# Loading the mixer norm gain for both layers during setup, swapping it between layers on GpSimd, and reordering the first loads and casts of the projection stage

A Trainium2 kernel in raw Bass, reviewed for correctness before it was run.

## The reference

~~~python
import math
import jax, jax.numpy as jnp
from jax import lax
import numpy as np
D_MODEL = 1024
BATCH = 1
SEQ = 1024
DEPTH = 2
DEC_BATCH = 8
DEC_SEQ = 1
PAST_LEN = 8192
PAGE_SIZE = 128
D_MIX = D_MODEL
S5_WIDTH = D_MIX // 4
S5_GROUP = 16
S5_GROUPS = S5_WIDTH // S5_GROUP
S5_STATE = 64
S5_DT_MIN = 1e-3
S5_DT_MAX = 1e-1
MLA_HEADS = 8
MLA_NOPE = 64
MLA_ROPE = 32
MLA_V = 64
MLA_WIDTH = MLA_HEADS * MLA_V
MLA_Q_LORA = D_MODEL // 4
MLA_KV_LORA = D_MODEL // 8
MLA_SCALE = (MLA_NOPE + MLA_ROPE) ** -0.5
ROPE_THETA = 10000.0
GLA_HEADS = 4
GLA_WIDTH = D_MIX - S5_WIDTH - MLA_WIDTH
GLA_DV = GLA_WIDTH // GLA_HEADS
GLA_DK = GLA_DV // 2
GLA_GATE_RANK = 16
GLA_GATE_NORM = 16.0
GLA_CHUNK = 64
D_FF = 11 * D_MODEL // 4
CONV_W = 3
QBLOCK = 128
RMS_EPS = 1e-6
NEG_INF = -1e30
IN_SPLITS = (S5_WIDTH, MLA_Q_LORA, MLA_KV_LORA, MLA_ROPE, GLA_HEADS * GLA_DK, GLA_HEADS * GLA_DK, GLA_WIDTH, GLA_GATE_RANK, GLA_WIDTH)
D_IN = sum(IN_SPLITS)
kernel_name = 'hymba_style_s5_mla_gla_convglu_step'
def _rmsnorm(x, g):
    x32 = x.astype(jnp.float32)
    y = x32 * lax.rsqrt(jnp.mean(x32 * x32, axis=-1, keepdims=True) + RMS_EPS)
    return (y * g.astype(jnp.float32)).astype(x.dtype)
def _rope(x, pos):
    half = MLA_ROPE // 2
    inv = ROPE_THETA ** (-jnp.arange(half, dtype=jnp.float32) / half)
    ang = pos.astype(jnp.float32)[:, None] * inv[None, :]
    cos = jnp.cos(ang)[None, :, None, :]
    sin = jnp.sin(ang)[None, :, None, :]
    x32 = x.astype(jnp.float32)
    x1, x2 = x32[..., :half], x32[..., half:]
    return jnp.concatenate([x1 * cos - x2 * sin, x1 * sin + x2 * cos], axis=-1).astype(x.dtype)
def _s5_combine(e1, e2):
    a1, b1 = e1
    a2, b2 = e2
    return a1 * a2, a2 * b1 + b2
def _s5_mixer(u, h0, a_re, a_im, log_dt, b_re, b_im, c_re, c_im, d, w_glu, b_glu):
    bsz, s = u.shape[:2]
    u32 = u.astype(jnp.float32).reshape(bsz, s, S5_GROUPS, S5_GROUP)
    lam = lax.complex(a_re.astype(jnp.float32), a_im.astype(jnp.float32))
    dt = jnp.exp(log_dt.astype(jnp.float32))[:, None]
    a_bar = jnp.exp(lam * dt)
    b_c = lax.complex(b_re.astype(jnp.float32), b_im.astype(jnp.float32))
    b_bar = ((a_bar - 1.0) / lam)[..., None] * b_c
    bu = jnp.einsum('bsgc,gpc->bsgp', u32.astype(jnp.complex64), b_bar)
    bu = bu.at[:, 0].add(a_bar[None] * h0)
    a_seq = jnp.broadcast_to(a_bar, bu.shape)
    _, h = lax.associative_scan(_s5_combine, (a_seq, bu), axis=1)
    c_c = lax.complex(c_re.astype(jnp.float32), c_im.astype(jnp.float32))
    y = jnp.real(jnp.einsum('bsgp,gcp->bsgc', h, c_c)) + d.astype(jnp.float32).reshape(S5_GROUPS, S5_GROUP) * u32
    y = jax.nn.gelu(y.reshape(bsz, s, S5_WIDTH))
    out = y * jax.nn.sigmoid(y @ w_glu.astype(jnp.float32) + b_glu.astype(jnp.float32))
    return out.astype(u.dtype), h[:, -1]
def _attn_block(q_lat, q_pe, q_pos, ckv, kpe, k_pos):
    s = (jnp.einsum('bqhl,bkl->bhqk', q_lat, ckv, preferred_element_type=jnp.float32)
         + jnp.einsum('bqhr,bkr->bhqk', q_pe, kpe, preferred_element_type=jnp.float32))
    mask = (k_pos[None, :] <= q_pos[:, None])[None, None]
    s = jnp.where(mask, s * MLA_SCALE, NEG_INF)
    p = jax.nn.softmax(s, axis=-1).astype(ckv.dtype)
    return jnp.einsum('bhqk,bkl->bqhl', p, ckv)
def _mla_attend(q_lat, q_pe, q_pos, ckv, kpe, k_pos):
    bsz, sq, h, l = q_lat.shape
    if sq > QBLOCK and sq % QBLOCK == 0:
        nb = sq // QBLOCK
        qb = q_lat.reshape(bsz, nb, QBLOCK, h, l).swapaxes(0, 1)
        pb = q_pe.reshape(bsz, nb, QBLOCK, h, MLA_ROPE).swapaxes(0, 1)
        posb = q_pos.reshape(nb, QBLOCK)
        out = lax.map(lambda a: _attn_block(a[0], a[1], a[2], ckv, kpe, k_pos), (qb, pb, posb))
        return out.swapaxes(0, 1).reshape(bsz, sq, h, l)
    return _attn_block(q_lat, q_pe, q_pos, ckv, kpe, k_pos)
def _mla_mixer(cq, ckv_raw, kpe_raw, pos, past, q_norm_g, w_qb, kv_norm_g, w_uk, w_uv):
    bsz, s = cq.shape[:2]
    q = (_rmsnorm(cq, q_norm_g) @ w_qb).reshape(bsz, s, MLA_HEADS, MLA_NOPE + MLA_ROPE)
    q_lat = jnp.einsum('bshn,lhn->bshl', q[..., :MLA_NOPE], w_uk)
    q_pe = _rope(q[..., MLA_NOPE:], pos)
    ckv = _rmsnorm(ckv_raw, kv_norm_g)
    kpe = _rope(kpe_raw[:, :, None, :], pos)[:, :, 0]
    if past is None:
        keys_ckv, keys_kpe, k_pos = ckv, kpe, pos
    else:
        past_ckv, past_kpe, past_pos = past
        keys_ckv = jnp.concatenate([past_ckv.astype(ckv.dtype), ckv], axis=1)
        keys_kpe = jnp.concatenate([past_kpe.astype(kpe.dtype), kpe], axis=1)
        k_pos = jnp.concatenate([past_pos, pos])
    o_lat = _mla_attend(q_lat, q_pe, pos, keys_ckv, keys_kpe, k_pos)
    o = jnp.einsum('bshl,lhv->bshv', o_lat, w_uv).reshape(bsz, s, MLA_WIDTH)
    return o, ckv, kpe
def _gla_chunked(q, k, v, logg, s0):
    bsz, s, h, dk = q.shape
    dv = v.shape[-1]
    c = math.gcd(s, GLA_CHUNK)
    n = s // c
    q = q.reshape(bsz, n, c, h, dk)
    k = k.reshape(bsz, n, c, h, dk)
    v = v.reshape(bsz, n, c, h, dv)
    b = jnp.cumsum(logg.reshape(bsz, n, c, h, dk), axis=2)
    b_last = b[:, :, -1:]
    qe = q * jnp.exp(b)
    ke = k * jnp.exp(-b)
    causal = jnp.tril(jnp.ones((c, c), dtype=bool))
    att = jnp.where(causal, jnp.einsum('bnihd,bnjhd->bnhij', qe, ke), 0.0)
    o_intra = jnp.einsum('bnhij,bnjhv->bnihv', att, v)
    u = jnp.einsum('bnjhd,bnjhv->bnhdv', k * jnp.exp(b_last - b), v)
    decay = jnp.exp(b_last[:, :, 0])
    def step(state, xs):
        dec, uc = xs
        return dec[..., None] * state + uc, state
    s_fin, s_prev = lax.scan(step, s0, (jnp.moveaxis(decay, 1, 0), jnp.moveaxis(u, 1, 0)))
    o_inter = jnp.einsum('bnihd,nbhdv->bnihv', qe, s_prev)
    return (o_intra + o_inter).reshape(bsz, s, h, dv), s_fin
def _gla_mixer(gq, gk, gv, glow, gr, s0, w_gate, b_gate, norm_g):
    bsz, s = gq.shape[:2]
    logg = jax.nn.log_sigmoid((glow @ w_gate + b_gate).astype(jnp.float32)) / GLA_GATE_NORM
    q = gq.astype(jnp.float32).reshape(bsz, s, GLA_HEADS, GLA_DK) * (GLA_DK ** -0.5)
    k = gk.astype(jnp.float32).reshape(bsz, s, GLA_HEADS, GLA_DK)
    v = gv.astype(jnp.float32).reshape(bsz, s, GLA_HEADS, GLA_DV)
    o, s_fin = _gla_chunked(q, k, v, logg.reshape(bsz, s, GLA_HEADS, GLA_DK), s0)
    o = _rmsnorm(o, norm_g.reshape(GLA_HEADS, GLA_DV)).reshape(bsz, s, GLA_WIDTH)
    out = o * jax.nn.silu(gr.astype(jnp.float32))
    return out.astype(gq.dtype), s_fin
def _conv_glu(x, buf, g, w_in, conv_w, conv_b, w_out):
    s = x.shape[1]
    hv = _rmsnorm(x, g) @ w_in
    val, gate = hv[..., :D_FF], hv[..., D_FF:]
    full = jnp.concatenate([buf.astype(gate.dtype), gate], axis=1)
    conv = conv_b + sum(conv_w[i] * full[:, i:i + s] for i in range(CONV_W))
    out = (jax.nn.gelu(conv) * val) @ w_out
    return out, full[:, -(CONV_W - 1):]
def _layer(x, pos, past, s5_h0, gla_s0, conv_buf, lw):
    h = _rmsnorm(x, lw['norm_mix_g'])
    p = h @ lw['w_in']
    cuts = np.cumsum(IN_SPLITS)[:-1].tolist()
    u_s5, cq, ckv_raw, kpe_raw, gq, gk, gv, glow, gr = jnp.split(p, cuts, axis=-1)
    o_s5, s5_h = _s5_mixer(u_s5, s5_h0, lw['s5_a_re'], lw['s5_a_im'], lw['s5_log_dt'], lw['s5_b_re'], lw['s5_b_im'],
                           lw['s5_c_re'], lw['s5_c_im'], lw['s5_d'], lw['s5_w_glu'], lw['s5_b_glu'])
    o_mla, ckv, kpe = _mla_mixer(cq, ckv_raw, kpe_raw, pos, past, lw['mla_q_norm_g'], lw['mla_w_qb'],
                                 lw['mla_kv_norm_g'], lw['mla_w_uk'], lw['mla_w_uv'])
    o_gla, gla_s = _gla_mixer(gq, gk, gv, glow, gr, gla_s0, lw['gla_w_gate'], lw['gla_b_gate'], lw['gla_norm_g'])
    mix = jnp.concatenate([o_s5, o_mla.astype(x.dtype), o_gla], axis=-1) @ lw['w_out']
    x = x + mix
    f, new_buf = _conv_glu(x, conv_buf, lw['norm_ffn_g'], lw['w_ffn_in'], lw['ffn_conv_w'], lw['ffn_conv_b'], lw['w_ffn_out'])
    x = x + f
    s5_out = jnp.stack([jnp.real(s5_h), jnp.imag(s5_h)], axis=-1)
    return x, ckv, kpe, s5_out, gla_s, new_buf
def setup_inputs(seed: int = 0) -> dict:
    key = jax.random.key(seed)
    ks = jax.random.split(key, 36)
    f32 = jnp.float32
    n_pages = PAST_LEN // PAGE_SIZE
    n_pool = (DEC_BATCH * n_pages * 5) // 4
    def nrm(i, shape, scale=1.0):
        return jax.random.normal(ks[i], shape, f32) * scale
    def gain(i, shape):
        return 1.0 + nrm(i, shape, 0.05)
    page_table = jax.random.permutation(ks[0], n_pool)[:DEC_BATCH * n_pages].reshape(DEC_BATCH, n_pages).astype(jnp.int32)
    return {
        'x_prompt': nrm(1, (BATCH, SEQ, D_MODEL)),
        'x_sample': nrm(2, (DEC_BATCH, DEC_SEQ, D_MODEL)),
        'cache_mla_ckv': nrm(3, (DEPTH, n_pool, PAGE_SIZE, MLA_KV_LORA)),
        'cache_mla_krope': nrm(4, (DEPTH, n_pool, PAGE_SIZE, MLA_ROPE)),
        'page_table': page_table,
        'state_s5': nrm(5, (DEPTH, DEC_BATCH, S5_GROUPS, S5_STATE, 2), 0.1),
        'state_gla': nrm(6, (DEPTH, DEC_BATCH, GLA_HEADS, GLA_DK, GLA_DV)),
        'state_ffn_conv': nrm(7, (DEPTH, DEC_BATCH, CONV_W - 1, D_FF)),
        'norm_mix_g': gain(8, (DEPTH, D_MODEL)),
        'w_in': nrm(9, (DEPTH, D_MODEL, D_IN), D_MODEL ** -0.5),
        's5_a_re': -0.5 + nrm(10, (DEPTH, S5_GROUPS, S5_STATE), 0.01),
        's5_a_im': math.pi * jnp.arange(S5_STATE, dtype=f32) + nrm(11, (DEPTH, S5_GROUPS, S5_STATE), 0.01),
        's5_log_dt': jax.random.uniform(ks[12], (DEPTH, S5_GROUPS), f32, math.log(S5_DT_MIN), math.log(S5_DT_MAX)),
        's5_b_re': nrm(13, (DEPTH, S5_GROUPS, S5_STATE, S5_GROUP), (2 * S5_GROUP) ** -0.5),
        's5_b_im': nrm(14, (DEPTH, S5_GROUPS, S5_STATE, S5_GROUP), (2 * S5_GROUP) ** -0.5),
        's5_c_re': nrm(15, (DEPTH, S5_GROUPS, S5_GROUP, S5_STATE), S5_STATE ** -0.5),
        's5_c_im': nrm(16, (DEPTH, S5_GROUPS, S5_GROUP, S5_STATE), S5_STATE ** -0.5),
        's5_d': nrm(17, (DEPTH, S5_WIDTH)),
        's5_w_glu': nrm(18, (DEPTH, S5_WIDTH, S5_WIDTH), S5_WIDTH ** -0.5),
        's5_b_glu': nrm(19, (DEPTH, S5_WIDTH), 0.01),
        'mla_q_norm_g': gain(20, (DEPTH, MLA_Q_LORA)),
        'mla_w_qb': nrm(21, (DEPTH, MLA_Q_LORA, MLA_HEADS * (MLA_NOPE + MLA_ROPE)), MLA_Q_LORA ** -0.5),
        'mla_kv_norm_g': gain(22, (DEPTH, MLA_KV_LORA)),
        'mla_w_uk': nrm(23, (DEPTH, MLA_KV_LORA, MLA_HEADS, MLA_NOPE), MLA_KV_LORA ** -0.5),
        'mla_w_uv': nrm(24, (DEPTH, MLA_KV_LORA, MLA_HEADS, MLA_V), MLA_KV_LORA ** -0.5),
        'gla_w_gate': nrm(25, (DEPTH, GLA_GATE_RANK, GLA_HEADS * GLA_DK), GLA_GATE_RANK ** -0.5),
        'gla_b_gate': nrm(26, (DEPTH, GLA_HEADS * GLA_DK), 0.01),
        'gla_norm_g': gain(27, (DEPTH, GLA_WIDTH)),
        'w_out': nrm(28, (DEPTH, D_MIX, D_MODEL), D_MIX ** -0.5),
        'norm_ffn_g': gain(29, (DEPTH, D_MODEL)),
        'w_ffn_in': nrm(30, (DEPTH, D_MODEL, 2 * D_FF), D_MODEL ** -0.5),
        'ffn_conv_w': nrm(31, (DEPTH, CONV_W, D_FF), CONV_W ** -0.5),
        'ffn_conv_b': nrm(32, (DEPTH, D_FF), 0.01),
        'w_ffn_out': nrm(33, (DEPTH, D_FF, D_MODEL), D_FF ** -0.5),
        'norm_final_g': gain(34, (D_MODEL,)),
    }
def reference(x_prompt, x_sample, cache_mla_ckv, cache_mla_krope, page_table, state_s5, state_gla, state_ffn_conv,
              norm_mix_g, w_in, s5_a_re, s5_a_im, s5_log_dt, s5_b_re, s5_b_im, s5_c_re, s5_c_im, s5_d, s5_w_glu, s5_b_glu,
              mla_q_norm_g, mla_w_qb, mla_kv_norm_g, mla_w_uk, mla_w_uv, gla_w_gate, gla_b_gate, gla_norm_g, w_out,
              norm_ffn_g, w_ffn_in, ffn_conv_w, ffn_conv_b, w_ffn_out, norm_final_g):
    bp, sp = x_prompt.shape[:2]
    bs, ss = x_sample.shape[:2]
    past_len = page_table.shape[1] * cache_mla_ckv.shape[2]
    pos_p = jnp.arange(sp)
    pos_s = past_len + jnp.arange(ss)
    past_pos = jnp.arange(past_len)
    xp, xd = x_prompt, x_sample
    ckv_p, kpe_p, s5_p, gla_p, conv_p = [], [], [], [], []
    ckv_s, kpe_s, s5_s, gla_s, conv_s = [], [], [], [], []
    for l in range(DEPTH):
        lw = dict(norm_mix_g=norm_mix_g[l], w_in=w_in[l], s5_a_re=s5_a_re[l], s5_a_im=s5_a_im[l], s5_log_dt=s5_log_dt[l],
                  s5_b_re=s5_b_re[l], s5_b_im=s5_b_im[l], s5_c_re=s5_c_re[l], s5_c_im=s5_c_im[l], s5_d=s5_d[l],
                  s5_w_glu=s5_w_glu[l], s5_b_glu=s5_b_glu[l], mla_q_norm_g=mla_q_norm_g[l], mla_w_qb=mla_w_qb[l],
                  mla_kv_norm_g=mla_kv_norm_g[l], mla_w_uk=mla_w_uk[l], mla_w_uv=mla_w_uv[l], gla_w_gate=gla_w_gate[l],
                  gla_b_gate=gla_b_gate[l], gla_norm_g=gla_norm_g[l], w_out=w_out[l], norm_ffn_g=norm_ffn_g[l],
                  w_ffn_in=w_ffn_in[l], ffn_conv_w=ffn_conv_w[l], ffn_conv_b=ffn_conv_b[l], w_ffn_out=w_ffn_out[l])
        xp, c1, k1, h1, g1, b1 = _layer(
            xp, pos_p, None,
            jnp.zeros((bp, S5_GROUPS, S5_STATE), jnp.complex64),
            jnp.zeros((bp, GLA_HEADS, GLA_DK, GLA_DV), jnp.float32),
            jnp.zeros((bp, CONV_W - 1, D_FF), xp.dtype), lw)
        ckv_p.append(c1.reshape(bp, sp // PAGE_SIZE, PAGE_SIZE, MLA_KV_LORA))
        kpe_p.append(k1.reshape(bp, sp // PAGE_SIZE, PAGE_SIZE, MLA_ROPE))
        s5_p.append(h1)
        gla_p.append(g1)
        conv_p.append(b1)
        past = (cache_mla_ckv[l][page_table].reshape(bs, past_len, MLA_KV_LORA),
                cache_mla_krope[l][page_table].reshape(bs, past_len, MLA_ROPE),
                past_pos)
        h0 = lax.complex(state_s5[l, ..., 0].astype(jnp.float32), state_s5[l, ..., 1].astype(jnp.float32))
        xd, c2, k2, h2, g2, b2 = _layer(xd, pos_s, past, h0, state_gla[l].astype(jnp.float32), state_ffn_conv[l], lw)
        ckv_s.append(c2)
        kpe_s.append(k2)
        s5_s.append(h2)
        gla_s.append(g2)
        conv_s.append(b2)
    y_prompt = _rmsnorm(xp, norm_final_g)
    y_sample = _rmsnorm(xd, norm_final_g)
    return (y_prompt, y_sample,
            jnp.stack(ckv_p), jnp.stack(kpe_p), jnp.stack(s5_p), jnp.stack(gla_p), jnp.stack(conv_p),
            jnp.stack(ckv_s), jnp.stack(kpe_s), jnp.stack(s5_s), jnp.stack(gla_s), jnp.stack(conv_s))
_drawn_inputs = setup_inputs
def setup_inputs(seed=0):
    import zlib
    import numpy as np
    out = dict(_drawn_inputs(seed))
    spreads = {}
    factors = {'cache_mla_ckv': 3.211,
     'cache_mla_krope': 5.81,
     's5_a_re': 15.954,
     's5_b_glu': 39.41,
     'mla_q_norm_g': 8.0,
     'gla_b_gate': 8.0,
     'ffn_conv_b': 7.254}
    for name, (base, spread) in spreads.items():
        noise = np.random.default_rng([zlib.crc32(name.encode()), seed]).standard_normal(out[name].shape)
        drawn = base * np.exp(spread * noise) if base else spread * noise
        out[name] = __import__('jax').numpy.asarray(drawn.astype(out[name].dtype))
    for name, factor in factors.items():
        out[name] = (out[name] * factor).astype(out[name].dtype)
    return out
~~~

## The kernel before

This version passed the check below.

Parts that the change does not touch are left out, as marked.

~~~python
import math
import concourse.bass as bass
from concourse import mybir
F32 = mybir.dt.float32
F32R = mybir.dt.float32r
I32 = mybir.dt.int32
U32 = mybir.dt.uint32
ALU = mybir.AluOpType
ACT = mybir.ActivationFunctionType
AX = mybir.AxisListType.X
P = 128
D_MODEL = 1024
SEQ = 1024
DEPTH = 2
SAMPLES = 8
PAST_LEN = 8192
PAGE = 128
TOKENS = SEQ + SAMPLES
NSPLIT = 3
NCOL = TOKENS // NSPLIT
KT = D_MODEL // P
S5_GROUPS, S5_CH, S5_STATE = 16, 16, 64
# ... lines 23 to 25 left out
HEADS, NOPE, ROPE, V_DIM, LATENT, Q_LORA = 8, 64, 32, 64, 128, 256
MLA_SCALE = (NOPE + ROPE) ** -0.5
GLA_HEADS, GLA_DK, GLA_DV, GLA_RANK, GLA_CHUNK = 4, 32, 64, 16, 64
GLA_NORM = 16.0
D_FF = 2816
FT = D_FF // P
EPS = 1e-6
NEG = -1e30
QT = SEQ // P
KEYS_ROW = 8
QW = P + SAMPLES
KEYS_GROUP = 4
GATHERS = PAST_LEN // (P * KEYS_ROW)
GROUPS = PAST_LEN // (P * KEYS_GROUP)
ROPE_ROW = 2 * KEYS_ROW
LAPS = GATHERS // 2
PAGES_GATHER = ROPE_ROW
ROWS_PAGE = PAGE // ROPE_ROW
C_U, C_CQ, C_CKV, C_KPE, C_GQ, C_GK, C_GV, C_GLOW, C_GR = 0, 256, 512, 640, 672, 800, 928, 1184, 1200
CONSTS = [("ident", P + 112), ("rope_swap", P), ("half_swap", P), ("causal", P), ("gla_mask", P),
          ("head_block", GLA_HEADS * GLA_DV), ("ones", P), ("chunk_reset", TOKENS), ("self_mask", SAMPLES),
          ("sign", 1), ("nsign", 1), ("row", 1), ("page_of", PAGES_GATHER)]
CONST_AT, _n = {}, 0
for _name, _w in CONSTS:
    CONST_AT[_name] = (_n, _w)
    _n += _w
CONST_COLS = _n
class Steps:
    def __init__(self, eng, sem, base=0):
        self.eng, self.sem, self.base, self.n = eng, sem, base, 0
    def link(self, ins):
        self.n += 1
        ins.then_inc(self.sem, 1)
        self.eng.wait_ge(self.sem, self.base + self.n)
V_MIX, V_FFN, V_FIN, V_CW, V_CB, V_D, V_BGLU, V_QN, V_KVN, V_BG, V_GN = 0, 8, 16, 24, 90, 112, 114, 116, 118, 119, 120
def n3(t):
    return t.rearrange("p (n j) -> p n j", n=NSPLIT)
class Trunk:
    def __init__(self, nc, I, O, scratch):
        self.nc, self.I, self.O, self.scratch = nc, I, O, scratch
        self.sems = []
        sb = self.sb
        self.xT = sb("xT", [P, KT, TOKENS])
        base = (nc.sbuf_base + 31) // 32 * 32
        self.hc = sb("hc", [P, KT, TOKENS])
        self.big = sb("big", [P, FT * TOKENS])
        self.wring = sb("wring", [P, 3 * D_FF])
        at = lambda name, shape, word, dt=F32R: nc.alloc_sbuf_tensor_at(name, shape, dt, offset=base + 4 * word)
        two = lambda name, shape, words: [at(f"{name}{i}", shape, w) for i, w in enumerate(words)]
        hidden = 3 * KT * TOKENS
        self.streamH = at("streamH", [P, KT, TOKENS], KT * TOKENS)
        self.streamL = at("streamL", [P, KT, TOKENS], 2 * KT * TOKENS)
        self.stream_raw = at("stream_raw", [P, KT, TOKENS], hidden, F32)
        self.hidH = two("hidH", [P, 2, TOKENS], (hidden, hidden + 4 * TOKENS))
        self.hidL = two("hidL", [P, 2, TOKENS], (hidden + 2 * TOKENS, hidden + 6 * TOKENS))
        tail = hidden + KT * TOKENS
        self.upH = two("upH", [P, KT, P], (6176, tail))
        self.upL = two("upL", [P, KT, P], (6176 + D_MODEL, tail + D_MODEL))
        self.downH = two("downH", [P, D_MODEL], (tail + 2 * D_MODEL, tail + 4 * D_MODEL))
        self.downL = two("downL", [P, D_MODEL], (tail + 3 * D_MODEL, tail + 5 * D_MODEL))
        big_at, wring_at = KT * TOKENS, KT * TOKENS + FT * TOKENS
        self.inH = at("inH", [P, KT, TOKENS], 0)
        self.inL = at("inL", [P, KT, TOKENS], wring_at)
# ... lines 89 to 93 left out
        self.s5par = sb("s5par", [P, 40, S5_GROUPS])
        self.vec = sb("vec", [P, 160])
        self.cbufT = sb("cbufT", [P, FT, 16])
        self.gtail = sb("gtail", [P, FT, 10])
        self.idx_f = sb("idx_f", [P, LAPS + GATHERS, SAMPLES])
        self.idx_i = sb("idx_i", [P, LAPS + GATHERS, SAMPLES], I32)
        self.small = sb("small", [P, 64])
        self.wg = sb("wg", [GLA_RANK, P])
        self.ps = nc.alloc_psum_tensor("ps", [P, 8, 512], F32)
    def sb(self, name, shape, dt=F32):
        return self.nc.alloc_sbuf_tensor(name, shape, dt)
    def sem(self, name):
        s = self.nc.alloc_semaphore(name)
# ... lines 107 to 119 left out
    def V(self, c, n=1):
        return self.vec[:, c:c + n]
    def psn(self, b):
        return self.ps[:, b:b + NSPLIT, 0:NCOL]
# ... lines 124 to 142 left out
    def of_layer(self, name):
        ap = self.I[name] if name in self.I else self.O[name]
        s = "abcde"[:len(ap.shape) - 1]
        return ap[bass.ds(self.layer, 1)].rearrange(f"z {' '.join(s)} -> (z {s[0]}) {' '.join(s[1:])}")
    def setup(self):
        nc, I, ps, xT, hc, big, vec, cst, idx_f = self.nc, self.I, self.ps, self.xT, self.hc, self.big, self.vec, self.cst, self.idx_f
        ident = self.C("ident", P)
        z_const = self.sem("z_const")
        z_load = self.sem("z_load")
        z_x = [self.sem(f"z_x{i}") for i in range(2)]
        z_tr = self.sem("z_tr")
        z_first = self.sem("z_first")
        z_even = self.sem("z_even")
        z_odd = self.sem("z_odd")
        z_xs = self.sem("z_xs")
        z_sq = self.sem("z_sq")
        z_sum = self.sem("z_sum")
        z_dve = self.sem("z_dve")
        xrow = big[:, 0:QT * D_MODEL].rearrange("p (t d) -> p t d", t=QT)
        xsrow = big[0:SAMPLES, QT * D_MODEL:(QT + 1) * D_MODEL]
        pages = SAMPLES * PAST_LEN // PAGE
        table, table_f = self.W(0, pages).bitcast(I32), self.W(pages, pages)
        square = [hc[:, k, :] for k in range(2)]
        with nc.Block() as block:
            @block.sync
            def _(sp):
                sp.dma_start(cst[:, :], I["consts"]).then_inc(z_const, 16)
                x = I["x_prompt"].rearrange("b (t p) d -> p (b t) d", p=P)
                sp.dma_start(xrow[:, 0:4], x[:, 0:4]).then_inc(z_x[0], 16)
                sp.dma_start(xsrow, I["x_sample"].rearrange("b s d -> (b s) d")).then_inc(z_x[1], 16)
                sp.dma_start(table, I["page_table"].rearrange("b n -> (b n)").partition_broadcast(P)).then_inc(z_load, 16)
                sp.dma_start(xrow[:, 4:8], x[:, 4:8]).then_inc(z_x[1], 16)
                sp.dma_start(vec[:, V_FIN:V_FIN + KT], I["norm_final_g"].rearrange("(k p) -> p k", p=P)).then_inc(z_load, 16)
                sp.wait_ge(z_load, 32)
            @block.tensor
            def _(pe):
                pe.wait_ge(z_const, 16)
                def transposes(half, k):
                    for t in range(4):
                        last = pe.transpose(ps[:, k % 4, t * P:(t + 1) * P], xrow[:, half * 4 + t, k * P:(k + 1) * P], ident)
                    last.then_inc(z_tr, 1)
                pe.wait_ge(z_x[0], 16)
                for k in range(KT):
                    if k >= 4:
                        pe.wait_ge(z_first, k - 3)
                    transposes(0, k)
                pe.wait_ge(z_x[1], 32)
                for k in range(KT):
                    last = pe.transpose(ps[:, 4, k * 8:k * 8 + 8], xsrow[:, k * P:(k + 1) * P], ident[0:SAMPLES, 0:SAMPLES])
                last.then_inc(z_tr, 1)
                for k in range(KT):
                    if k < 4:
                        pe.wait_ge(z_first, k + 5)
                    else:
                        pe.wait_ge((z_even, z_odd)[k % 2], k // 2 - 1)
                    transposes(1, k)
            @block.scalar
            def _(act):
                def squares(half, k):
                    cols = slice(512 * half, 512 if half == 0 else TOKENS)
                    if k >= 3:
                        act.wait_ge(z_sum, 6 * half + k - 2)
# ... lines 205 to 222 left out
            def _(dve):
# ... lines 224 to 226 left out
                def indices():
                    dve.wait_ge(z_const, 16)
                    dve.wait_ge(z_load, 32)
                    s.link(dve.tensor_copy(table_f, table))
                    picked = table_f.rearrange("p (x q) -> p x q", q=PAGES_GATHER)
                    s.link(dve.tensor_tensor(picked, picked, self.C("page_of").unsqueeze(1).to_broadcast([P, pages // PAGES_GATHER, PAGES_GATHER]), ALU.mult))
                    page = self.W(2 * pages, pages // PAGES_GATHER)
                    s.link(dve.reduce_sum(page, picked, AX))
                    page = page.rearrange("p (b g) -> p b g", b=SAMPLES)
                    rope_row = idx_f[:, 0:LAPS, :]
                    s.link(dve.tensor_scalar(rope_row.rearrange("p g b -> p b g"), page, float(ROWS_PAGE), self.C("row"), ALU.mult, ALU.add))
                    for half in range(2):
                        dve.tensor_scalar(idx_f[:, LAPS + half:LAPS + GATHERS:2, :], rope_row, 2.0, float(half), ALU.mult, ALU.add).then_inc(z_dve, 1)
                def add(half, k):
                    cols = slice(512 * half, 512 if half == 0 else TOKENS)
                    dve.wait_ge(z_sq, 7 * half + k + 1)
                    if k >= 2:
                        dve.wait_ge(z_sum, 6 * half + k - 1)
                    dve.tensor_tensor(self.rstd[:, cols], self.rstd[:, cols], square[k % 2][:, cols], ALU.add).then_inc(z_sum, 1)
                for k in range(1, KT - 1):
                    add(0, k)
                indices()
                for k in range(KT):
                    if k % 2 == 1:
                        dve.wait_ge(z_tr, KT + k + 2)
                        dve.tensor_copy(xT[:, k, 512:SEQ], ps[:, k % 4, :]).then_inc(z_odd, 1)
                    if k >= 2:
                        add(1, k - 1)
    def project(self):
        nc, ps, xT, hc, rstd, wring, s5par = self.nc, self.ps, self.xT, self.hc, self.rstd, self.wring, self.s5par
        L, T, V, C = self.of_layer, self.T, self.V, self.C
        a_vec = self.sem("a_vec")
        a_gate = self.sem("a_gate")
        a_w = [self.sem(f"a_w{i}") for i in range(4)]
        a_wh = self.sem("a_wh")
        a_wl = self.sem("a_wl")
        a_sq = self.sem("a_sq")
        a_stat = self.sem("a_stat")
        a_var = self.sem("a_var")
        a_rs = self.sem("a_rs")
        a_h = self.sem("a_h")
        a_l = self.sem("a_l")
        a_prep = self.sem("a_prep")
        a_mm = self.sem("a_mm")
        a_ev = self.sem("a_ev")
        a_s5in = self.sem("a_s5in")
        a_s5z = self.sem("a_s5z")
        a_s5e = self.sem("a_s5e")
        a_ct = self.sem("a_ct")
        a_dve = self.sem("a_dve")
        a_qs = self.sem("a_qs")
        a_qa = self.sem("a_qa")
        a_cs = self.sem("a_cs")
        a_nm = self.sem("a_nm")
        a_ln = self.sem("a_ln")
        a_nr = self.sem("a_nr")
        tiles = [(9, [(C_CQ, P, 0)]), (10, [(C_CQ + P, P, 0)]), (11, [(C_CKV, P, 0)]),
                 (12, [(C_KPE, ROPE, q * ROPE) for q in range(4)]),
                 (0, [(C_U, P, 0)]), (1, [(C_U + P, P, 0)]), (2, [(C_GQ, P, 0)]), (3, [(C_GK, P, 0)]),
                 (4, [(C_GV, P, 0)]), (5, [(C_GV + P, P, 0)]), (6, [(C_GR, P, 0)]), (7, [(C_GR + P, P, 0)]),
# ... lines 287 to 315 left out
        Z, G = self.Z, self.G
        b256 = lambda a: a.unsqueeze(2).to_broadcast([P, S5_GROUPS, S5_CH])
        sg, nsg = C("sign"), C("nsign")
        with nc.Block() as block:
            @block.gpsimd
            def _(pool):
                rows = L("s5_a_re").rearrange("g p -> p g"), L("s5_a_im").rearrange("g p -> p g")
                par_in = {"LR": rows[0], "LI": rows[1]}
                n = 0
                for name, src in par_in.items():
                    for half in range(2):
                        pool.dma_start(par(name)[half * 64:half * 64 + 64, :], src).then_inc(a_s5in, 16)
                        n += 1
                pool.dma_start(par("DT"), L("s5_log_dt").partition_broadcast(P)).then_inc(a_s5in, 16)
                b_re, b_im = (L(x).rearrange("g p c -> p g c") for x in ("s5_b_re", "s5_b_im"))
                for half, (x, y) in enumerate(((b_re, b_im), (b_im, b_re))):
                    pool.dma_start(B[half * 64:half * 64 + 64], x).then_inc(a_s5in, 16)
                    pool.dma_start(Bsw[half * 64:half * 64 + 64], y).then_inc(a_s5in, 16)
                c_re, c_im = (L(x).rearrange("g c p -> (g c) p") for x in ("s5_c_re", "s5_c_im"))
                for m in range(2):
                    for o, (x, y) in enumerate(((c_re, c_im), (c_im, c_re))):
                        pool.dma_start(craw[:, o, m, 0:64], x[m * P:(m + 1) * P]).then_inc(a_s5in, 16)
                        pool.dma_start(craw[:, o, m, 64:128], y[m * P:(m + 1) * P]).then_inc(a_s5in, 16)
                for dst, name, k in ((V_FFN, "norm_ffn_g", KT), (V_D, "s5_d", 2), (V_BGLU, "s5_b_glu", 2),
                                     (V_QN, "mla_q_norm_g", 2), (V_KVN, "mla_kv_norm_g", 1), (V_BG, "gla_b_gate", 1),
                                     (V_GN, "gla_norm_g", 2), (V_CB, "ffn_conv_b", FT)):
                    pool.dma_start(V(dst, k), L(name).rearrange("(k p) -> p k", p=P)).then_inc(a_s5in, 16)
                for i in range(3):
                    pool.dma_start(V(V_CW + FT * i, FT), L("ffn_conv_w")[i].rearrange("(k p) -> p k", p=P)).then_inc(a_s5in, 16)
                pool.wait_ge(a_qs, 2)
                pool.tensor_tensor(T(2), T(2), T(3), ALU.add).then_inc(a_qa, 1)
            S5_IN = 16 * (5 + 4 + 8 + 8 + 3)
            @block.sync
            def _(sp):
                sp.dma_start(V(V_MIX, KT), L("norm_mix_g").rearrange("(k p) -> p k", p=P)).then_inc(a_vec, 16)
                sp.dma_start(self.wg[:, :], L("gla_w_gate")).then_inc(a_gate, 16)
                for m, (_, parts) in enumerate(tiles):
                    before = [j for j in range(m) if home[j] == home[m]]
                    if before:
                        sp.wait_ge(a_mm, before[-1] + 1)
                    if home[m] == 2:
                        sp.wait_ge(a_prep, 1)
                    for src, n, at in parts:
                        sp.dma_start(slot(m, "raw")[:, :, at:at + n], w_in[:, :, src:src + n]).then_inc(a_w[home[m]], 16)
                sp.wait_ge(a_gate, 16)
            @block.tensor
            def _(pe):
                for m, (dst, parts) in enumerate(tiles):
                    pe.wait_ge(a_wl, m + 1)
                    if m == 1:
                        pe.wait_ge(a_var, 1)
                    if m >= 2:
                        pe.wait_ge(a_ev, m - 1)
                    for k in range(KT):
                        if m == 0 and k == 2:
                            pe.wait_ge(a_sq, 1)
                            self.product(pe, 3, [(ones, rstd[:, :]), (ones, T(0))]).then_inc(a_stat, 1)
                        if m == 0:
                            pe.wait_ge(a_l, k + 1)
                        if m == 4 and k == 4:
                            pe.wait_ge(a_ln, 2)
                            for i, squares in enumerate((T(2), T(4))):
                                last = pe.matmul(ps[:, 6, SAMPLES * i:SAMPLES * (i + 1)], ones, squares[:, SEQ:TOKENS], start=True, stop=True)
                            last.then_inc(a_nm, 1)
                        wH, wL = slot(m, "H")[:, k, :], slot(m, "L")[:, k, :]
                        for i, (w, x) in enumerate(((wH, self.inH), (wL, self.inH), (wH, self.inL))):
                            for n in range(NSPLIT):
                                last = pe.matmul(ps[0:cols[m], 3 * (m % 2) + n, 0:NCOL], w, x[:, k, n * NCOL:(n + 1) * NCOL],
                                                 start=(k == 0 and i == 0), stop=(k == KT - 1 and i == 2))
                    last.then_inc(a_mm, 1)
                    if m in (2, 3):
                        if m == 2:
                            pe.wait_ge(a_qa, 1)
                        else:
                            pe.wait_ge(a_cs, 1)
                            pe.wait_ge(a_ln, 1)
                        for i in range(2):
                            last = pe.matmul(ps[:, 6 + i, :], ones, T(2 if m == 2 else 4)[:, i * 512:(i + 1) * 512], start=True, stop=True)
                        last.then_inc(a_nm, 1)
                    if m == 4:
                        pe.wait_ge(a_ln, 4)
                        pe.wait_ge(a_s5in, S5_IN)
                        for o in range(2):
                            for j in range(2):
                                last = pe.transpose(ps[:, 6 + o, j * P:(j + 1) * P], craw[:, o, j, :], ident)
                        last.then_inc(a_ct, 1)
            @block.scalar
            def _(act):
                def high_weights(m):
                    act.wait_ge(a_w[home[m]], 16 * sum(len(tiles[j][1]) for j in range(m + 1) if home[j] == home[m]))
                    act.activation(slot(m, "H"), slot(m, "raw"), ACT.Copy).then_inc(a_wh, 1)
                act.activation(T(0), xT[:, KT - 1, :], ACT.Square).then_inc(a_sq, 1)
                act.wait_ge(a_vec, 16)
                def high(k):
                    act.activation(self.inH[:, k, :], xT[:, k, :], ACT.Copy, scale=V(V_MIX + k)).then_inc(a_h, 1)
                for k in range(3):
                    high(k)
                high_weights(0)
                for k in range(3, KT):
                    high(k)
                high_weights(1)
                act.wait_ge(a_stat, 1)
                act.activation(n3(rstd[:, :]), self.psn(3), ACT.Ln, scale=1.0 / D_MODEL, bias=self.small[:, 20:21]).then_inc(a_var, 1)
                act.wait_ge(a_var, 1)
                act.activation(rstd[:, :], rstd[:, :], ACT.Exp, scale=-0.5).then_inc(a_rs, 1)
                def functions(n):
                    act.wait_ge(a_s5z, n)
                    if n == 1:
                        act.activation(par("dt"), par("DT"), ACT.Exp).then_inc(a_s5e, 1)
                    elif n == 2:
                        act.activation(par("er"), par("x"), ACT.Exp).then_inc(a_s5e, 1)
                    elif n == 3:
                        act.activation(par("s"), par("r"), ACT.Sin).then_inc(a_s5e, 1)
                        act.activation(par("c"), par("r2"), ACT.Sin).then_inc(a_s5e, 1)
                eps = self.small[:, 20:21]
                norms = ((norm_q, Q_LORA, self.small[:, 21:22]), (norm_kv, LATENT, 0.0))
                functions(1)
                high_weights(2)
                functions(2)
                functions(3)
                high_weights(3)
                act.wait_ge(a_ev, 2)
                for i in range(2):
                    act.activation(T(2 + i), T(9 + i), ACT.Square).then_inc(a_qs, 1)
                high_weights(4)
                act.wait_ge(a_ev, 3)
                act.activation(T(4), T(11), ACT.Square).then_inc(a_cs, 1)
# ... lines 443 to 456 left out
            def _(dve):
                s = Steps(dve, a_dve)
                TT, TS, STT = dve.tensor_tensor, dve.tensor_scalar, dve.scalar_tensor_tensor
# ... lines 460 to 462 left out
                def low(k):
                    dve.wait_ge(a_h, k + 1)
                    STT(self.inL[:, k, :], xT[:, k, :], V(V_MIX + k), self.inH[:, k, :], ALU.mult, ALU.subtract).then_inc(a_l, 1)
                def drain(m):
                    dve.wait_ge(a_mm, m + 1)
# ... lines 468 to 569 left out
                for m in range(len(tiles)):
# ... lines 571 to 598 left out
                    if m == 10:
                        dve.wait_ge(a_nr, 2)
                        STT(T(11), T(11), V(V_KVN), norm_kv, ALU.mult, ALU.mult)
                        for i in range(2):
                            STT(T(9 + i), T(9 + i), V(V_QN + i), norm_q, ALU.mult, ALU.mult)
    def pair_homes(self):
        at = 3 * D_FF - 4 * 256 - 2 * P - HEADS * V_DIM
# ... lines 606 to 627 left out
    def s5_gla(self):
# ... lines 629 to 686 left out
        self.pair_w, self.pair_v, self.rope_in = (nc.alloc_semaphore(n) for n in ("pair_w", "pair_v", "rope_in"))
        R1 = 13 * TOKENS
        HW = SAMPLES + 1 + S5_CHUNKS
        YW = SAMPLES + S5_CHUNKS
        XW = YW + SAMPLES
        Z, G = self.Z, self.G
        X = big[:, R1 + 4112:R1 + 4112 + 16 * XW].rearrange("p (g k) -> p g k", g=16)
# ... lines 694 to 697 left out
        H = W(2048 + 16 * HW, 16 * HW).rearrange("p (g k) -> p g k", g=16)
# ... lines 699 to 704 left out
        Y = hc[:, 2:5, :].rearrange("p m n -> p (m n)")[:, 0:16 * YW].rearrange("p (g k) -> p g k", g=16)
# ... lines 706 to 719 left out
        RING = 6
# ... lines 721 to 725 left out
        S = [take(256) for _ in range(RING)]
# ... lines 727 to 733 left out
        SC = GLA_DK ** -0.5
        NB = QT
        GLU_BANK = (3, 0)
        V_BANKS = 6
        SWAP_V, SWAP_W = (6, 7, 6, 7), (2, 3, 4, 5)
        with nc.Block() as block:
# ... lines 740 to 793 left out
            def _(pe):
# ... lines 795 to 816 left out
                pe.wait_ge(b_ke, 9)
                self.product(pe, 5, [(self.wg[:, :], T(8)[0:GLA_RANK, :])]).then_inc(b_z, 1)
                pe.wait_ge(b_x, 160)
                pe.wait_ge(b_h0, 1)
# ... lines 821 to 941 left out
            def _(act):
# ... lines 943 to 960 left out
                act.wait_ge(b_z, 1)
                act.activation(n3(gate), self.psn(5), ACT.Identity, bias=V(V_BG)).then_inc(b_gz, 1)
                for i in range(V_BANKS):
                    act.wait_ge(b_v, i + 1)
# ... lines 965 to 1002 left out
                def sigmoid(m):
                    act.wait_ge(b_g, m + 1)
                    act.activation(n3(sgm[:, m, :]), self.psn(GLU_BANK[m]), ACT.Sigmoid, bias=V(V_BGLU + m)).then_inc(b_sg, 1)
                for n in range(NB + 1):
                    w = P if n < NB else SAMPLES
# ... lines 1008 to 1026 left out
            def _(dve):
                s = Steps(dve, b_dve)
                STT, TT = dve.scalar_tensor_tensor, dve.tensor_tensor
# ... lines 1030 to 1096 left out
                TS = dve.tensor_scalar
# ... lines 1098 to 1110 left out
                def residual(m):
                    dve.wait_ge(b_yt, 64)
                    STT(yT[:, m, 0:SEQ].rearrange("p (t k) -> p t k", t=S5_STEP),
                        T(m)[:, 0:SEQ].rearrange("p (k t) -> p t k", t=S5_STEP), V(V_D + m),
                        yT[:, m, 0:SEQ].rearrange("p (t k) -> p t k", t=S5_STEP), ALU.mult, ALU.add).then_inc(b_du, 1)
                    STT(yT[:, m, SEQ:TOKENS], T(m)[:, SEQ:TOKENS], V(V_D + m), yT[:, m, SEQ:TOKENS], ALU.mult, ALU.add).then_inc(b_du, 1)
                def gated(m):
                    dve.wait_ge(b_sg, m + 1)
# ... lines 1119 to 1149 left out
                def finish(n):
# ... lines 1151 to 1153 left out
                    for m in range(2):
                        last = STT(hc[:, 6 + m, n * P:n * P + w], ps[:, 6 + n % 2, 256 + m * P:256 + m * P + w], V(V_GN + m), T(6 + m)[:, n * P:n * P + w],
                                   ALU.mult, ALU.mult)
                    last.then_inc(c_fin, 1)
# ... lines 1158 to 1175 left out
    def mla_prompt(self):
        nc, ps, hc, rstd, big = self.nc, self.ps, self.hc, self.rstd, self.big
        L, T, V, C, W = self.of_layer, self.T, self.V, self.C, self.W
# ... lines 1179 to 1209 left out
        self.first_k, self.first_r = nc.alloc_semaphore("first_k"), nc.alloc_semaphore("first_r")
# ... lines 1211 to 1234 left out
        KQ = NOPE + ROPE
        PAIRS = HEADS // 2
        NV = 2 * QT
        order = [(z, q) for j in range(4) for z in range(2) for q in (QT - 1 - j, j)]
        units = [(p, z, q) for p in range(PAIRS) for z, q in order]
        NU = len(units)
# ... lines 1241 to 1243 left out
        STEPS = "DAAADDDAAD"
        NS = len(STEPS)
        step_at = {v: j for j, v in enumerate((0, 1, 2, 4, 5, 6, 8, 9, 10, 12))}
        VALUES_BANK = 7
# ... lines 1248 to 1270 left out
        W_LOADS = 16 * 9
        with nc.Block() as block:
# ... lines 1273 to 1491 left out
            def _(dve):
                TT, TS, STT = dve.tensor_tensor, dve.tensor_scalar, dve.scalar_tensor_tensor
# ... lines 1494 to 1585 left out
    def mla_sample(self):
        nc, ps, hc, big = self.nc, self.ps, self.hc, self.big
        L, T, V, C, W = self.of_layer, self.T, self.V, self.C, self.W
# ... lines 1589 to 1596 left out
        self.first_w = nc.alloc_semaphore("first_w")
# ... lines 1598 to 1616 left out
        KB = [self.first_keys + [None] * 4, [None] * SAMPLES]
# ... lines 1618 to 1623 left out
        KSETS = 2
        KT_ = [take(4 * 512, "big") for _ in range(KSETS)]
        RB = [self.first_rope, take(4 * ROPE_ROW * ROPE).rearrange("p (b x) -> p b x", b=4)]
# ... lines 1627 to 1647 left out
        GR = 2 * GATHERS
        S_BANK, V_BANK, RING = 3, (5, 6), ((0, 1), (2, 7))
# ... lines 1650 to 1675 left out
        with nc.Block() as block:
# ... lines 1677 to 1686 left out
            def _(pool):
                for n in range(GATHERS):
                    slot, lap = n % 2, n // 2
                    for z in range(2):
# ... lines 1691 to 1700 left out
                        for b in range(4 * z, 4 * z + 4):
                            at = bass.IndirectOffsetOnAxis(self.idx_i[:, LAPS + n, b:b + 1].bitcast(U32), 0)
                            pool.indirect_dma_start(KB[slot][b], None, ckv_rows, at).then_inc(f_k[slot][z], 16)
                pool.tensor_scalar(self.idx_f[:, 0:LAPS, :], self.idx_f[:, 0:LAPS, :], float(krope_rows.shape[0] // DEPTH), None, ALU.add)
                pool.tensor_scalar(self.idx_f[:, LAPS:, :], self.idx_f[:, LAPS:, :], float(ckv_rows.shape[0] // DEPTH), None, ALU.add)
            @block.tensor
            def _(pe):
# ... lines 1708 to 1850 left out
            def _(dve):
                TT, TS, STT = dve.tensor_tensor, dve.tensor_scalar, dve.scalar_tensor_tensor
# ... lines 1853 to 1929 left out
    def out_and_ffn(self):
        nc, ps, xT, hc, rstd = self.nc, self.ps, self.xT, self.hc, self.rstd
        L, V, C, vec = self.of_layer, self.V, self.C, self.vec
        ident, ones = C("ident", P), C("ones")
        o_w = self.first_w
# ... lines 1935 to 1983 left out
        cbuf = self.cbufT[:, :, :].rearrange("p f (b i) -> p f b i", b=SAMPLES)
        cpar = vec[:, V_CW:V_CW + 4 * FT].rearrange("p (i f) -> p f i", i=4)
        w_out = L("w_out").rearrange("(k p) n -> p k n", p=P)
        raw_out = [self.out_raw(m) for m in range(KT)]
        wH, wL = self.downH, self.downL
        out_bank = lambda m: 3 * ((m + 1) % 2)
        TT_BANKS = (FT + 3) // 4
        LINKS = 5
        PAIRS = FT // 2
# ... lines 1993 to 2008 left out
        with nc.Block() as block:
# ... lines 2010 to 2017 left out
                    sp.dma_start(raw[u], w_up[:, :, (1 - u) * D_FF:(1 - u) * D_FF + P]).then_inc(g_w[u], 16)
                sp.wait_ge(o_wl, 3)
                sp.dma_start(craw, L("state_ffn_conv").rearrange("b i f -> (b i) f")).then_inc(g_in, 16)
                def up_weights(f):
                    for u in range(2):
                        sp.wait_ge(g_ws[u], f + 1)
                        sp.dma_start(raw[u], w_up[:, :, bass.ds(f * P + (1 - u) * D_FF, P)]).then_inc(g_w[u], 16)
                def down_weights(f):
                    sp.wait_ge(g_ds, f + 1)
                    sp.dma_start(raw_down.unsqueeze(1), w_down[:, bass.ds(f, 1), :]).then_inc(g_wo, 16)
                for f in range(1, 3):
                    up_weights(f)
                with sp.Fori(0, FT - 3) as f:
                    down_weights(f)
                    up_weights(f + 3)
                for f in range(FT - 3, FT):
                    down_weights(f)
                sp.dma_start(L("new_conv_sample")[:, 0, :], L("state_ffn_conv")[:, 1, :]).then_inc(g_out, 16)
                sp.wait_ge(g_te, TT_BANKS)
                sp.dma_start(L("new_conv_prompt").rearrange("b i f -> (b i) f"), crow[0:2]).then_inc(g_out, 16)
                sp.dma_start(L("new_conv_sample")[:, 1, :], crow[2:10]).then_inc(g_out, 16)
                sp.wait_ge(g_out, 48)
            @block.gpsimd
            def _(pool):
                pool.wait_ge(o_sum, KT - 2)
                for x in g:
                    last = pool.memset(x[:, 0:2], 0.0)
                last.then_inc(g_ce, 1)
            @block.tensor
            def _(pe):
                def mixed_ready(k):
                    pe.wait_ge(o_l, k + 1)
                def out(m):
                    pe.wait_ge(o_wl, m + 1)
                    if m >= 2:
                        pe.wait_ge(o_ev, m - 1)
                    terms = [(wH[m % 2][:, k * P:(k + 1) * P], wL[m % 2][:, k * P:(k + 1) * P], sH[:, k, :], sL[:, k, :])
                             for k in range(KT)]
                    if m < KT - 1:
                        self.split_product(pe, out_bank(m), terms, mixed_ready if m == 0 else None).then_inc(o_mm, 1)
                        return
                    for k, (wh, wl, xh, xl) in enumerate(terms):
                        for i, (w, x) in enumerate(((wh, xh), (wl, xh), (wh, xl))):
                            for n in range(NSPLIT):
                                last = pe.matmul(ps[:, out_bank(m) + n, 0:NCOL], w, x[:, n * NCOL:(n + 1) * NCOL],
                                                 start=(k == 0 and i == 0), stop=(k == KT - 1 and i == 2))
                        last.then_inc(o_last, 1)
                for m in range(KT):
                    out(m)
                    if m == 4:
                        pe.wait_ge(g_in, 16)
                        for f in range(FT):
                            last = pe.transpose(ps[:, 6, f * 16:f * 16 + 16], craw[:, f * P:(f + 1) * P], ident[0:16, 0:16])
                        last.then_inc(g_ct, 1)
                def stream_ready(k):
                    if k == 0:
                        pe.wait_ge(o_ev, KT - 1)
# ... lines 2075 to 2118 left out
            def _(act):
# ... lines 2120 to 2132 left out
                def stream_high(k):
                    act.activation(sH[:, k, :], xT[:, k, :], ACT.Copy, scale=V(V_FFN + k)).then_inc(g_h, 1)
                for k in range(KT):
                    act.activation(sH[:, k, :], hc[:, k, :], ACT.Copy).then_inc(o_h, 1)
# ... lines 2137 to 2198 left out
            def _(dve):
                TT, TS, STT = dve.tensor_tensor, dve.tensor_scalar, dve.scalar_tensor_tensor
# ... lines 2201 to 2203 left out
                def stream_low(k):
                    dve.wait_ge(g_h, k + 1)
                    STT(sL[:, k, :], xT[:, k, :], V(V_FFN + k), sH[:, k, :], ALU.mult, ALU.subtract).then_inc(g_hl, 1)
                def out_weights(m):
                    dve.wait_ge(o_wh, m + 1)
# ... lines 2209 to 2289 left out
    def final(self):
        nc, ps, xT, hc, big, rstd = self.nc, self.ps, self.xT, self.hc, self.big, self.rstd
        C, V = self.C, self.V
# ... lines 2293 to 2297 left out
        HALF = D_MODEL // 2
# ... lines 2299 to 2302 left out
        RING = 3
        order = {}
        with nc.Block() as block:
# ... lines 2306 to 2333 left out
            def _(act):
                act.activation(square, xT[:, KT - 1, :], ACT.Square).then_inc(h_sq, 1)
                act.activation(self.small[:, 16:17], ones[:, 0:1], ACT.Sqrt)
                for k in range(2):
                    act.activation(hc[:, k, :], xT[:, k, :], ACT.Copy, scale=V(V_FIN + k)).then_inc(h_ga, 1)
                act.wait_ge(h_var, 2)
                for r in roots:
# ... lines 2341 to 2348 left out
            def _(dve):
                for k in range(2, 4):
                    dve.tensor_scalar(hc[:, k, :], xT[:, k, :], V(V_FIN + k), None, ALU.mult).then_inc(h_gd, 1)
                dve.wait_ge(h_ss, 1)
                for r, x in zip(roots, (ps[:, 7, 0:QT], ps[0:SAMPLES, 7, QT:QT + 1])):
# ... lines 2354 to 2376 left out
OUTPUTS = {
    "y_prompt": (1, SEQ, D_MODEL), "y_sample": (SAMPLES, 1, D_MODEL),
    "new_ckv_prompt": (DEPTH, 1, QT, PAGE, LATENT), "new_krope_prompt": (DEPTH, 1, QT, PAGE, ROPE),
    "new_s5_prompt": (DEPTH, 1, S5_GROUPS, S5_STATE, 2), "new_gla_prompt": (DEPTH, 1, GLA_HEADS, GLA_DK, GLA_DV),
    "new_conv_prompt": (DEPTH, 1, 2, D_FF), "new_ckv_sample": (DEPTH, SAMPLES, 1, LATENT),
    "new_krope_sample": (DEPTH, SAMPLES, 1, ROPE), "new_s5_sample": (DEPTH, SAMPLES, S5_GROUPS, S5_STATE, 2),
    "new_gla_sample": (DEPTH, SAMPLES, GLA_HEADS, GLA_DK, GLA_DV), "new_conv_sample": (DEPTH, SAMPLES, 2, D_FF),
}
def trunk(nc, I, O, scratch):
    t = Trunk(nc, I, O, scratch)
    t.setup()
    t.end_stage()
    with nc.Fori(0, DEPTH) as layer:
        t.layer = layer
        for stage in (t.project, t.s5_gla, t.mla_prompt, t.mla_sample, t.out_and_ffn):
            stage()
# ... lines 2393 to 2418 left out
def kernel(**inputs):
# ... lines 2420 to 2425 left out
    I = {n: nc.dram_tensor(f"in_{n}", a.shape, mybir.dt.from_np(a.dtype), kind="ExternalInput").ap() for n, a in arrays.items()}
    O = {n: nc.dram_tensor(f"out_{n}", s, F32, kind="ExternalOutput").ap() for n, s in OUTPUTS.items()}
    scratch = {"s5_u": nc.dram_tensor("scratch_u", (2 * P, TOKENS), F32, kind="Internal").ap(),
               "s5_y": nc.dram_tensor("scratch_y", (2 * P, S5_STEP, SAMPLES + S5_CHUNKS), F32, kind="Internal").ap(),
               "gla_v": nc.dram_tensor("scratch_v", (SAMPLES, GLA_HEADS * GLA_DV), F32, kind="Internal").ap()}
# ... lines 2431 to 2435 left out
~~~

## The change

The projection stage used to begin each layer by fetching `norm_mix_g`, and ScalarE waited on that small strided load before it could cast the stream. The change loads both layers' gains once in `setup`, layer 0 into `V_MIX` and layer 1 into the new columns `V_NEXT`. GpSimd copies `V_NEXT` over `V_MIX` late in the layer, so the next projection starts with its gain on chip. The weight tiles now lead the SP queue, with the gate weight behind the second tile, and ScalarE casts the first weights after two stream tiles instead of three.

~~~diff
--- before.py
+++ after.py
@@ -56,9 +56,9 @@
     def link(self, ins):
         self.n += 1
         ins.then_inc(self.sem, 1)
         self.eng.wait_ge(self.sem, self.base + self.n)
-V_MIX, V_FFN, V_FIN, V_CW, V_CB, V_D, V_BGLU, V_QN, V_KVN, V_BG, V_GN = 0, 8, 16, 24, 90, 112, 114, 116, 118, 119, 120
+V_MIX, V_FFN, V_FIN, V_CW, V_CB, V_D, V_BGLU, V_QN, V_KVN, V_BG, V_GN, V_NEXT = 0, 8, 16, 24, 90, 112, 114, 116, 118, 119, 120, 122
 def n3(t):
     return t.rearrange("p (n j) -> p n j", n=NSPLIT)
 class Trunk:
     def __init__(self, nc, I, O, scratch):
@@ -172,9 +172,11 @@
                 sp.dma_start(xsrow, I["x_sample"].rearrange("b s d -> (b s) d")).then_inc(z_x[1], 16)
                 sp.dma_start(table, I["page_table"].rearrange("b n -> (b n)").partition_broadcast(P)).then_inc(z_load, 16)
                 sp.dma_start(xrow[:, 4:8], x[:, 4:8]).then_inc(z_x[1], 16)
                 sp.dma_start(vec[:, V_FIN:V_FIN + KT], I["norm_final_g"].rearrange("(k p) -> p k", p=P)).then_inc(z_load, 16)
-                sp.wait_ge(z_load, 32)
+                for layer, at in ((0, V_MIX), (DEPTH - 1, V_NEXT)):
+                    sp.dma_start(vec[:, at:at + KT], I["norm_mix_g"][layer].rearrange("(k p) -> p k", p=P)).then_inc(z_load, 16)
+                sp.wait_ge(z_load, 64)
             @block.tensor
             def _(pe):
                 pe.wait_ge(z_const, 16)
                 def transposes(half, k):
@@ -254,9 +256,8 @@
                         add(1, k - 1)
     def project(self):
         nc, ps, xT, hc, rstd, wring, s5par = self.nc, self.ps, self.xT, self.hc, self.rstd, self.wring, self.s5par
         L, T, V, C = self.of_layer, self.T, self.V, self.C
-        a_vec = self.sem("a_vec")
         a_gate = self.sem("a_gate")
         a_w = [self.sem(f"a_w{i}") for i in range(4)]
         a_wh = self.sem("a_wh")
         a_wl = self.sem("a_wl")
@@ -346,18 +347,18 @@
                 pool.tensor_tensor(T(2), T(2), T(3), ALU.add).then_inc(a_qa, 1)
             S5_IN = 16 * (5 + 4 + 8 + 8 + 3)
             @block.sync
             def _(sp):
-                sp.dma_start(V(V_MIX, KT), L("norm_mix_g").rearrange("(k p) -> p k", p=P)).then_inc(a_vec, 16)
-                sp.dma_start(self.wg[:, :], L("gla_w_gate")).then_inc(a_gate, 16)
                 for m, (_, parts) in enumerate(tiles):
                     before = [j for j in range(m) if home[j] == home[m]]
                     if before:
                         sp.wait_ge(a_mm, before[-1] + 1)
                     if home[m] == 2:
                         sp.wait_ge(a_prep, 1)
                     for src, n, at in parts:
                         sp.dma_start(slot(m, "raw")[:, :, at:at + n], w_in[:, :, src:src + n]).then_inc(a_w[home[m]], 16)
+                    if m == 1:
+                        sp.dma_start(self.wg[:, :], L("gla_w_gate")).then_inc(a_gate, 16)
                 sp.wait_ge(a_gate, 16)
             @block.tensor
             def _(pe):
                 for m, (dst, parts) in enumerate(tiles):
@@ -404,15 +405,14 @@
                 def high_weights(m):
                     act.wait_ge(a_w[home[m]], 16 * sum(len(tiles[j][1]) for j in range(m + 1) if home[j] == home[m]))
                     act.activation(slot(m, "H"), slot(m, "raw"), ACT.Copy).then_inc(a_wh, 1)
                 act.activation(T(0), xT[:, KT - 1, :], ACT.Square).then_inc(a_sq, 1)
-                act.wait_ge(a_vec, 16)
                 def high(k):
                     act.activation(self.inH[:, k, :], xT[:, k, :], ACT.Copy, scale=V(V_MIX + k)).then_inc(a_h, 1)
-                for k in range(3):
+                for k in range(2):
                     high(k)
                 high_weights(0)
-                for k in range(3, KT):
+                for k in range(2, KT):
                     high(k)
                 high_weights(1)
                 act.wait_ge(a_stat, 1)
                 act.activation(n3(rstd[:, :]), self.psn(3), ACT.Ln, scale=1.0 / D_MODEL, bias=self.small[:, 20:21]).then_inc(a_var, 1)
@@ -2042,8 +2042,9 @@
                 pool.wait_ge(o_sum, KT - 2)
                 for x in g:
                     last = pool.memset(x[:, 0:2], 0.0)
                 last.then_inc(g_ce, 1)
+                pool.tensor_copy(self.V(V_MIX, KT), self.V(V_NEXT, KT))
             @block.tensor
             def _(pe):
                 def mixed_ready(k):
                     pe.wait_ge(o_l, k + 1)
~~~

## The check

The check is the build for the chip, then a run in the instruction-level simulator with its race detector on. The run must end, and the outputs must be finite and agree with the reference within bounds. The ways it can end:

A. it passes
B. a data race: two accesses to the same memory (SBUF, PSUM or DRAM) that nothing orders, a PSUM bank conflict among them
C. a semaphore race: a wait that different increments can meet, or an increment or clear that is not ordered with a wait and can change what the wait sees
D. deadlock or hang: instructions wait on each other for ever, whether the build finds the cycle, the simulator stops, or the run times out
E. NaN or inf turns up in an output or on the way
F. wrong values: finite, but they differ from the reference by more than the check allows
G. a read of memory that was never written or still holds another tile's data, or an access out of bounds
H. the build refuses the kernel: no space, an operand or instruction that the hardware rules do not allow, or a check of the builder such as low-precision accumulation
I. the chip stops the program with an error

## The review, before the run

**Semaphore `z_load` in `setup` (highest risk).** Before the change two DMAs raised it: the page table and `norm_final_g`. The total was 32, and both waits asked for 32, so each waited for everything.

Two `norm_mix_g` loads now also do `.then_inc(z_load, 16)`, which makes the total 4 × 16 = 64. SP's own wait was raised to `sp.wait_ge(z_load, 64)`. The other waiter is VectorE in `indices()`, which still reads `dve.wait_ge(z_load, 32)`. No hunk touches that line.

Any two of the four loads can supply 32. Of the six pairs, three leave out the page table: final + mix0, final + mix1 and mix0 + mix1. Partial completions from several loads can also add up to 32.

SP issues all four without waiting in between. Issue order does put the table first, but the Trainium skill's DMA page ("DMA: Bandwidth & Descriptors") says completion is not FIFO per issuing engine. It also says that two in-flight DMAs sharing a semaphore can fill each other's count.

The next VectorE instruction is `s.link(dve.tensor_copy(table_f, table))`, which reads 512 words per partition that the table load writes. No other line orders that read: `z_const` covers only the constants, and SP's wait for 64 guards only the stage end. VectorE reaches `indices()` after six `add(0, k)` steps, so the data has probably landed by then, but that is timing and not order.

The rest of the file avoids this pattern. `z_x` is split into two semaphores although both serve one queue. `z_x[1]` is awaited at its full 32, `g_out` at its full 48, and `f_k[slot][z]` is split by slot and half.

**`V_MIX` and `V_NEXT`.** `V_GN` holds columns 120 and 121, so `V_NEXT` takes 122 to 129 of 160. No visible use overlaps it. Layer 0's gain is covered by SP's wait for 64 and the end of the stage.

**The GpSimd copy.** `pool.tensor_copy(self.V(V_MIX, KT), self.V(V_NEXT, KT))` carries no increment. Its readers, `high(k)` and `low(k)`, are in the next trip's `project`, behind the block end. The passing version already leaves trailing unsignalled writes there, such as the `idx_f` updates. Nothing visible in `out_and_ffn` reads `V_MIX`. With `DEPTH` = 2 the second trip's copy rewrites the same values. The operands are SBUF float32, legal on GpSimd.

**Removal of `a_vec`.** Its allocation, its increment and ScalarE's wait all go. VectorE's `low(k)` waits on `a_h`, so it is still behind ScalarE. A leftover use in unseen lines would break the build, but nothing suggests one.

**`wg`.** The load moves behind tile 1 and is still awaited by `sp.wait_ge(a_gate, 16)`. Its reader is in `s5_gla`. Safe.

**Cast order.** `high_weights(0)` now comes before `high(2)`. It waits only for its DMA, so ScalarE cannot be blocked by VectorE there. Counts remain eight on `a_h` and one on `a_wh` per tile. No cycle appears, even if VectorE takes `low(2)` before the first low weights.

**Shapes and numerics.** `I["norm_mix_g"][layer]` is a 1024-vector rearranged to [128, 8], as before. The gain values and the arithmetic are unchanged.

**Least trust.** `dve.wait_ge(z_load, 32)` in `indices()`. A detector that asks which increments may satisfy a wait should reject it. If it tracked only memory, it could report the table instead. If it treated one queue's completions as ordered, the kernel would pass.

Chances: A 17%, B 11%, C 66%, D 1%, E 1%, F 1%, G 1%, H 2%, I 0%.

Forecast: C.

## The result

The version failed with a semaphore race.

~~~text
SemaphoreRace: DVE (I-259) waits for semaphore $101 z_load >= 32, which can be met by SP (I-76) (incremented it to 16), SP (I-78) (incremented it to 32) and also by SP (I-79) (incremented it to 48), SP (I-80) (incremented it to 64): on hardware the wait may pass after either.
~~~

## The repair

A later version passed the same check. Against the failing version:

~~~diff
--- before.py
+++ after.py
@@ -143,18 +143,19 @@
     def of_layer(self, name):
         ap = self.I[name] if name in self.I else self.O[name]
         s = "abcde"[:len(ap.shape) - 1]
         return ap[bass.ds(self.layer, 1)].rearrange(f"z {' '.join(s)} -> (z {s[0]}) {' '.join(s[1:])}")
     def setup(self):
         nc, I, ps, xT, hc, big, vec, cst, idx_f = self.nc, self.I, self.ps, self.xT, self.hc, self.big, self.vec, self.cst, self.idx_f
         ident = self.C("ident", P)
         z_const = self.sem("z_const")
         z_load = self.sem("z_load")
+        z_mix = self.sem("z_mix")
         z_x = [self.sem(f"z_x{i}") for i in range(2)]
         z_tr = self.sem("z_tr")
         z_first = self.sem("z_first")
         z_even = self.sem("z_even")
         z_odd = self.sem("z_odd")
         z_xs = self.sem("z_xs")
         z_sq = self.sem("z_sq")
         z_sum = self.sem("z_sum")
         z_dve = self.sem("z_dve")
@@ -168,20 +169,21 @@
             def _(sp):
                 sp.dma_start(cst[:, :], I["consts"]).then_inc(z_const, 16)
                 x = I["x_prompt"].rearrange("b (t p) d -> p (b t) d", p=P)
                 sp.dma_start(xrow[:, 0:4], x[:, 0:4]).then_inc(z_x[0], 16)
                 sp.dma_start(xsrow, I["x_sample"].rearrange("b s d -> (b s) d")).then_inc(z_x[1], 16)
                 sp.dma_start(table, I["page_table"].rearrange("b n -> (b n)").partition_broadcast(P)).then_inc(z_load, 16)
                 sp.dma_start(xrow[:, 4:8], x[:, 4:8]).then_inc(z_x[1], 16)
                 sp.dma_start(vec[:, V_FIN:V_FIN + KT], I["norm_final_g"].rearrange("(k p) -> p k", p=P)).then_inc(z_load, 16)
                 for layer, at in ((0, V_MIX), (DEPTH - 1, V_NEXT)):
-                    sp.dma_start(vec[:, at:at + KT], I["norm_mix_g"][layer].rearrange("(k p) -> p k", p=P)).then_inc(z_load, 16)
-                sp.wait_ge(z_load, 64)
+                    sp.dma_start(vec[:, at:at + KT], I["norm_mix_g"][layer].rearrange("(k p) -> p k", p=P)).then_inc(z_mix, 16)
+                sp.wait_ge(z_mix, 32)
+                sp.wait_ge(z_load, 32)
             @block.tensor
             def _(pe):
                 pe.wait_ge(z_const, 16)
                 def transposes(half, k):
                     for t in range(4):
                         last = pe.transpose(ps[:, k % 4, t * P:(t + 1) * P], xrow[:, half * 4 + t, k * P:(k + 1) * P], ident)
                     last.then_inc(z_tr, 1)
                 pe.wait_ge(z_x[0], 16)
                 for k in range(KT):
~~~

## Which parts matter

Each of these was run through the same check:

- only the part of the repair at lines 152 to 152 (from `z_x = [self.sem(f"z_x{i}") for i in range(2)]`) of the failing version: failed with a semaphore race, as before

## Why

**The fault.** The change made `z_load` count four loads where it had counted two, and raised only one of its two waits. `setup` raises it on SP in this order: the page table, `norm_final_g`, then the two new `norm_mix_g` loads, which also carry `.then_inc(z_load, 16)`. The total is 4 × 16 = 64.

SP's own wait was raised to `sp.wait_ge(z_load, 64)`. VectorE's wait in `indices()` stayed at `dve.wait_ge(z_load, 32)`. Before the change 32 was the full total and meant that both loads had landed. After it, 32 is half the total and can mean any two loads, or parts of several.

**The message.** The tool lists the increments in the order of its run: I-76 to 16, I-78 to 32, I-79 to 48, I-80 to 64. These fit the code order: table, `norm_final_g`, then the two gains. I-77 then fits the second `xrow` load, which stands between them and raises `z_x[1]`.

In that order I-76 and I-78 meet the wait for 32. SP puts no wait between the four loads, so nothing orders I-79 and I-80 after the wait or behind the earlier completions. The tool therefore says the wait "can be met by" either pair.

**What the wait protects.** The next VectorE instruction after the wait is `s.link(dve.tensor_copy(table_f, table))`, which reads the 512 words per partition written by the table load. If the wait passes on parts of several loads, nothing else orders that read after the rest of the table load. `z_const` covers only the constants, and SP's wait for 64 holds SP, not VectorE.

**The repair.** It allocates `z_mix` and moves the gain loads' increments onto it. `z_load` is again raised only by the table and `norm_final_g`, so its total is 32 and VectorE's unchanged wait for 32 means both have landed. This is a cure: the other increments can no longer reach that count.

The waits `sp.wait_ge(z_mix, 32)` and `sp.wait_ge(z_load, 32)` belong to the move. The first keeps the gains complete before SP leaves the stage. The second must come down from 64, because `z_load` now stops at 32 and a wait for 64 would never be met (arithmetic, not run).

The part that was run alone is the new allocation line above `z_x`. It failed with the same race. A spare semaphore changes nothing until the increments use it, so the cure lies in the changed `then_inc` and the waits that go with it. Those lines were not run without the allocation, and together could not be, since two of the three name `z_mix`.

**Lines with no part in it.** The GpSimd copy from `V_NEXT` to `V_MIX`, the removal of `a_vec`, the later `wg` load and the new cast order are the same in the version that passed.

**Not settled.** Raising VectorE's wait to 64 should also remove the ambiguity, at the cost of waiting for the gains there; not run. The failing run does not show that any table word was read early. The order of its increments suggests that the data was in place in the simulator.

## On a chip

It could do harm on a chip: VectorE may build the gather indices from table words that have not landed, so that `mla_sample` fetches wrong cache rows. This rests on the code and on the Trainium skill's DMA page ("DMA: Bandwidth & Descriptors"), which says completions are not FIFO per issuing engine and that loads sharing a semaphore can fill each other's count. How often it would happen is not shown; VectorE first runs six `add(0, k)` steps, which makes an early read less likely.

## The review in hindsight

The forecast was right, and the deciding step was to count every waiter of `z_load` rather than only the one in the diff: "The other waiter is VectorE in `indices()`, which still reads `dve.wait_ge(z_load, 32)`. No hunk touches that line." The new total of 64 then made 32 an ambiguous count.

Noting that partial completions from several loads can also add up to 32 showed that the ambiguity matters: the page table, the one load that the wait exists for, may then not have landed in full. The review also refused to take issue order as completion order. Choosing C over B followed from asking whether the detector checks which increments may satisfy a wait or tracks only memory, and the message showed that it checks the increments.

## What to carry to other kernels

When a change adds an increment to an existing semaphore, find every wait on it in every engine's block, including lines the diff does not touch, and recompute what each count means. A wait for less than the total over several unordered DMAs does not say which of them landed, even when one queue issued them all. Give the new loads their own semaphore and move both their increments and their waits to it; allocating it alone left the race as it was.
